# A change to a kernel

A Trainium2 kernel in raw Bass. Each change is traced through the code before it is run; then its result is given, and at the end why.

## The inputs

From the reference program:

~~~python
D_MODEL = 1024
BATCH = 1
SEQ = 512
DEPTH = 2
MIX_WIDTH = D_MODEL
M_HEADS = 4
M_HEAD_DIM = (MIX_WIDTH // 2) // M_HEADS
M_WIDTH = M_HEADS * M_HEAD_DIM
A_HEADS = 8
A_HEAD_DIM = (MIX_WIDTH - M_WIDTH) // A_HEADS
A_WIDTH = A_HEADS * A_HEAD_DIM
D_FF = 4 * D_MODEL
CONV_WIDTH = 5
M_CHUNK = 64
DILATED_PATTERNS = ((128, 1), (512, 4), (2048, 16))
BAND_BLOCK = 64
ROPE_THETA = 10000.0
NORM_EPS = 1e-6
NEG_INF = -1e30
IN_SPLITS = (M_WIDTH, M_WIDTH, M_WIDTH, M_WIDTH, 2 * M_HEADS, 2 * M_HEADS, A_WIDTH, A_WIDTH, A_WIDTH)
IN_WIDTH = 4 * M_WIDTH + 4 * M_HEADS + 3 * A_WIDTH
DEPTH_2 = 1
CTX_LEN = 256
GRID_W = 64
N_MOD = 6
EPS = 1e-6
DA_HEADS = 8
DA_QK = 64
DA_V = 2 * DA_QK
DA_QK_COLS = DA_HEADS * 2 * DA_QK
DA_WIDTH = DA_HEADS * DA_V
ROPE_FREQS = DA_QK // 4
Q_BLOCK = 128
RW_HEADS = 16
RW_HEAD = 64
RW_WIDTH = RW_HEADS * RW_HEAD
RW_W_LORA = 64
RW_A_LORA = 64
RW_G_LORA = 128
RW_SHIFT_CH = 3 * RW_WIDTH + RW_W_LORA + RW_A_LORA + RW_G_LORA
L2_EPS = 1e-12
def setup_inputs(seed=0):
    out = dict(first_inputs(seed))
    for name, value in second_inputs(seed + 1).items():
        if name != "x":
            out[name + "_2"] = value
    return out
def setup_inputs(seed=0):
    import zlib
    import numpy as np
    out = dict(_drawn_inputs(seed))
    spreads = {}
    factors = {'gate_i_b': 8.0,
     'head_norm_g': 3.387,
     'b_mod_2': 3.077,
     'norm1_g_2': 3.926,
     'q_norm_g_2': 25.964,
     'k_norm_g_2': 25.741,
     'diff_out_g_2': 39.896,
     'rw_w_up_2': 5.708,
     'rw_a_up_2': 4.034,
     'rw_ln_g_2': 54.44,
     'rw_ln_b_2': 64.0,
     'norm2_g_2': 24.112,
     'diff_lambda_2': 3.581,
     'rw_a0_2': 2.791}
    for name, (base, spread) in spreads.items():
        noise = np.random.default_rng([zlib.crc32(name.encode()), seed]).standard_normal(out[name].shape)
        drawn = base * np.exp(spread * noise) if base else spread * noise
        out[name] = jnp.asarray(drawn.astype(out[name].dtype))
    for name, factor in factors.items():
        out[name] = (out[name] * factor).astype(out[name].dtype)
    return out
~~~

## The kernel

This version passes the check below. Parts that the changes do not touch are left out, as marked.

~~~python
from contextlib import ExitStack
import concourse.bass as bass
from concourse import mybir
F32 = mybir.dt.float32
F32R = mybir.dt.float32r
U32 = mybir.dt.uint32
I32 = mybir.dt.int32
ALU = mybir.AluOpType
ACT = mybir.ActivationFunctionType
AX = mybir.AxisListType
P = 128
D = 1024
DC = D // P
S = 512
ST = S // P
DEPTH = 2
# ... lines 17 to 22 left out
NB = 512
QC = 2
# ... lines 25 to 28 left out
class Split:
    def __init__(self, hi, lo):
        self.hi, self.lo = hi, lo
    def __getitem__(self, index):
        return Split(self.hi[index], self.lo[index])
class Joined:
    def __init__(self, first, second, n):
        self.first, self.second, self.n = first, second, n
    def __getitem__(self, index):
        rows, c, cols = index
        return self.first[rows, c, cols] if c < self.n else self.second[rows, c - self.n, cols]
class SplitBlock:
    def __init__(self, ring, b):
        self.ring, self.b = ring, b
    def __getitem__(self, index):
        rows, c, cols = index
        slot = (self.b * QUARTERS + c // QC) % SPLIT_RING
        return self.ring[rows, slot, c % QC, cols]
class Plain(list):
    def __init__(self, pairs, after, wait=None):
        super().__init__(pairs)
        self.after, self.wait = after, wait
class Turns(list):
    def __init__(self, rows, wait):
        super().__init__(rows)
        self.wait = wait
class Share:
    def __init__(self, arena):
        self.arena, self.at = arena, 0
# ... lines 58 to 91 left out
def sbuf_split(ctx, nc, name, shape):
    return Split(ctx.enter_context(nc.sbuf_tensor(name + "_hi", shape, F32R)),
                 ctx.enter_context(nc.sbuf_tensor(name + "_lo", shape, F32R)))
class Chain:
    def __init__(self, eng, sem, base=0):
        self.eng, self.sem, self.base, self.n = eng, sem, base, 0
# ... lines 98 to 101 left out
class Phase:
    count = 0
    def __init__(self, nc, names):
        self.nc, self.names = nc, names
    def __enter__(self):
        Phase.count += 1
        self.sems = [self.nc.alloc_semaphore(f"{n}_{Phase.count}") for n in self.names]
# ... lines 109 to 118 left out
def load_phase(nc, loads):
    with Phase(nc, ["small_loaded"]) as (block, small_loaded):
        @block.sync
        def _(sp):
            for dst, src in loads:
                sp.dma_start(dst, src).then_inc(small_loaded, 16)
            sp.wait_ge(small_loaded, 16 * len(loads))
class NormLead(Side):
    names = ["squares_summed", "mean_ready", "root_taken", "inverse_ready", "rows_scaled", "transposed", "hi_scaled",
             "operand_ready"]
    def __init__(self, nc, T, x, xn, gain, hT):
        self.nc, self.T, self.x, self.xn, self.gain, self.hT = nc, T, x, xn, gain, hT
# ... lines 131 to 158 left out
        psum, ident = self.T["psum"], self.T["ident"]
# ... lines 160 to 173 left out
            self.nc.vector.scalar_tensor_tensor(self.hT.lo[:, c, :], self.T["psum"][:, c, :], self.gain(c),
                                                self.hT.hi[:, c, :].bitcast(F32), ALU.mult, ALU.subtract
                                                ).then_inc(self.operand_ready, 1)
# ... lines 177 to 179 left out
class MlpSide(NormLead):
    SLOTS, TILES = 2, 3 * DC
    names = NormLead.names + ["cond_loaded", "mod_loaded0", "mod_loaded1", "mod_summed", "cols_stored"]
    def __init__(self, nc, T, x, xn, gain, hT, weights, cond, cols_d):
        NormLead.__init__(self, nc, T, x, xn, gain, hT)
        self.weights, self.cond_d, self.cols_d, self.cols = weights, cond, cols_d, T["mod_cols"]
        room = T["amask"][:].rearrange("p t n -> p (t n)")
        self.slots = [room[:, i * D:(i + 1) * D] for i in range(self.SLOTS)]
        self.cond = T["tabs"][:, 0:2 * D].rearrange("p (w n) -> p w n", w=2)
        self.junk = T["tabs"][:, 2 * D:3 * D]
# ... lines 190 to 201 left out
    def scalar(self, act, chain, b, g):
# ... lines 203 to 210 left out
        if h == self.at(self.TILES - 1) + 1:
            act.wait_ge(self.mod_summed, self.sums_before(self.TILES))
            self.nc.scalar.dma_start(self.cols_d, self.cols[:]).then_inc(self.cols_stored, 16)
# ... lines 214 to 226 left out
        before = self.sums_before(m) + which
# ... lines 228 to 232 left out
class ModulatedLead(NormLead):
    names = NormLead.names + ["whole_ready"]
    def __init__(self, nc, T, x, xn, which, whole, hT):
        NormLead.__init__(self, nc, T, x, xn, None, hT)
        self.whole, self.affine = whole, T["affine"][:, which]
# ... lines 238 to 248 left out
            nc.vector.tensor_scalar(whole[:, c, :], self.T["psum"][:, c, :], affine[:, 0, c:c + 1],
                                    affine[:, 1, c:c + 1], ALU.mult, ALU.add).then_inc(self.whole_ready, 1)
# ... lines 251 to 254 left out
def gemm_phase(nc, psum, blocks, tail=None, raw_ring=RAW_RING, side=None, early=None, once=False):
    with ExitStack() as ctx:
# ... lines 257 to 270 left out
        for b, (src, groups) in enumerate(blocks):
# ... lines 272 to 283 left out
        with Phase(nc, names + (side.names if side else [])) as (block, *sems):
# ... lines 285 to 291 left out
            if side:
                side.bind(landed, *sems[own:])
# ... lines 294 to 298 left out
            def _(sp):
# ... lines 300 to 308 left out
            def _(pe):
# ... lines 310 to 343 left out
            def each(eng, which, split, chain, beside=None, ahead=None):
# ... lines 345 to 352 left out
                for b in range(len(blocks)):
                    groups = [i for i in range(len(flat)) if flat[i][0] == b]
                    for i in groups:
# ... lines 356 to 361 left out
                        _b, rows, cols, pairs, evac, e, bank = flat[i][:7]
                        if e == which and evac is not None:
# ... lines 364 to 369 left out
                            evac(chain, psum[0:rows, bank, 0:cols]).then_inc(emptied[e], 1)
# ... lines 371 to 373 left out
            def _(act):
# ... lines 375 to 393 left out
            def _(dve):
# ... lines 395 to 406 left out
            def _(pool):
# ... lines 408 to 413 left out
def hybrid_layer(nc, l, T):
    psum, ident, x = T["psum"], T["ident"], T["x"]
    cols, stats = T["cols"], T["stats"]
    I = T["in"]
# ... lines 418 to 423 left out
    qkpad = mixing.enter_context(nc.sbuf_tensor("qkpad", [P, 8, S + 4], F32))
    with ExitStack() as ctx:
        def sb(name, shape, dt=F32):
            return mixing.enter_context(nc.sbuf_tensor(name, shape, dt))
# ... lines 428 to 468 left out
        side = MixerPreparation(nc, T, x, xn, gain(0), hT, qkpad, v_ext, mo, gates, av, y, gains, params, T["tables"],
# ... lines 470 to 483 left out
        gemm_phase(nc, psum, blocks, raw_ring=2, side=side)
    room = qkpad[:].rearrange("p j n -> p (j n)")
    first_raw = [room[:, i * QC * NB:(i + 1) * QC * NB].rearrange("p (c n) -> p c n", c=QC) for i in range(4)]
    with nc.sbuf_tensor("weighted", [P, 3, 10 * P], F32) as weighted:
# ... lines 488 to 503 left out
    with ExitStack() as ctx:
        hT = sbuf_split(ctx, nc, "hT_mlp", [P, DC, S])
        uT = sbuf_split(ctx, nc, "uT", [P, HB, S])
        xn = ctx.enter_context(nc.sbuf_tensor("normed_rows", [P, ST, D], F32))
# ... lines 508 to 540 left out
        gemm_phase(nc, psum, blocks, tail=low_part, raw_ring=2,
                   side=MlpSide(nc, T, x, xn, gain(8), hT, I["w_mod"][l], T["cond_d"].to_broadcast([P, 2, D]),
                                T["cols_d"][l]))
class MixerPreparation(NormLead):
# ... lines 545 to 549 left out
    def __init__(self, nc, T, x, xn, gain, hT, qkpad, v_ext, mo, gates, av, y, gains, params, tables, aqk, part,
                 qp, rows, maxima_d):
        self.aqk, self.part, self.qp, self.rows, self.maxima_d = aqk, part, qp, rows, maxima_d
        NormLead.__init__(self, nc, T, x, xn, gain, hT)
        self.gains, self.params, self.tables = gains, params, tables
        self.qkpad, self.v_ext, self.mo, self.gates = qkpad, v_ext, mo, gates
        room = av[:].rearrange("p t n -> p (t n)")
        self.conv = room[:, 0:2 * S].rearrange("p (i n) -> p i n", i=2)
        self.lse = room[0:4, 2 * S:4 * S].rearrange("p (d n) -> p d n", d=2)
        room = y[:].rearrange("p t n -> p (t n)")
        self.G = room[0:4, 0:2 * S].rearrange("p (d n) -> p d n", d=2)
        self.E = room[0:4, 2 * S:4 * S].rearrange("p (d n) -> p d n", d=2)
        self.M = gates[0:4, 0:2, :]
# ... lines 563 to 578 left out
    def gpsimd(self, pool):
        nc = self.nc
        for to, src in self.gains:
            nc.gpsimd.dma_start(to, src).then_inc(self.gains_loaded, 16)
        for to, src in self.params:
            nc.gpsimd.dma_start(to, src).then_inc(self.params_loaded, 16)
# ... lines 585 to 589 left out
        for to, src in self.tables:
            nc.gpsimd.dma_start(to, src).then_inc(self.tables_loaded, 16)
# ... lines 592 to 687 left out
def mixer_phase(nc, T, side, qkpad, v_ext, mo, y, aqk, av, qp, rows, wt, slots, yT, weights):
    psum, ident, amask = T["psum"], T["ident"], T["amask"]
# ... lines 690 to 697 left out
    with ExitStack() as ctx:
        def sb(name, shape, dt=F32):
            return ctx.enter_context(nc.sbuf_tensor(name, shape, dt))
# ... lines 701 to 719 left out
        def weighted(n, j, lo, hi):
            d = n % 2
            first = sum(span(d, i)[1] - span(d, i)[0] for i in range(j)) - span(d, j)[0]
# ... lines 723 to 728 left out
        with Phase(nc, names) as (
# ... lines 730 to 741 left out
            def _(sp):
# ... lines 743 to 747 left out
                for to, src in weights:
                    sp.dma_start(to, src).then_inc(weights_loaded, 16)
                sp.wait_ge(weights_loaded, 16 * len(weights))
            @block.gpsimd
            def _(pool):
# ... lines 753 to 756 left out
            def _(pe):
# ... lines 758 to 773 left out
                def memory_values(n):
# ... lines 775 to 778 left out
                    for t in range(ST):
                        src = list(range(0, t + 1)) if d == 0 else list(range(t, ST))
# ... lines 781 to 841 left out
            def _(dve):
# ... lines 843 to 942 left out
            def _(act):
# ... lines 944 to 1026 left out
CT = CTX // P
N_ALL = CTX + S
# ... lines 1029 to 1038 left out
PEER_HEADS, N_KEYS, TOPK = 8, 128, 16
SLOTS = PEER_HEADS * TOPK
RING = 6
def modulation_phase(nc, T, x, xn, sb):
    I, psum, affine, gate_rows, ident = T["in"], T["psum"], T["affine"], T["gate_rows"], T["ident"]
    cols = sb("mod_cols_sb", [P, DEPTH, 4, DC])
    X0, C0, X1, X2 = range(4)
    ctx_rows, fg, diag = sb("ctx_rows", [P, CT, D]), sb("fg", [P, D]), sb("gate_diag", [P, 2, DC, P])
    bcol, gn, modc = sb("bcol", [P, 6, DC]), sb("gn", [P, 2, DC]), sb("modc", [P, 6, DC])
    gcol = sb("gate_cols", [P, 2, DC])
    ones, st, st6 = sb("ones_all", [P, P]), sb("final_stats", [P, 4, ST]), sb("norm_stats", [P, 4, AT])
    names = ["cols_loaded", "fg_loaded", "ctx_loaded", "small_loaded", "ones_set", "squares_summed", "mean_ready",
             "root_taken", "inverse_ready", "x_final", "norm_squares", "norm_mean", "norm_root", "norm_inverse",
             "rows_scaled", "gate_columns", "gate_diagonal", "gate_spread", "gate_taken", "vec_step"]
    with Phase(nc, names) as (block, cols_loaded, fg_loaded, ctx_loaded, small_loaded, ones_set, squares_summed,
                              mean_ready, root_taken, inverse_ready, x_final, norm_squares, norm_mean, norm_root,
                              norm_inverse, rows_scaled, gate_columns, gate_diagonal, gate_spread, gate_taken,
                              vec_step):
        def tile(t):
# ... lines 1058 to 1072 stand in the diff
            nc.gpsimd.tensor_tensor(gcol[:, 0, :], cols[:, 0, X1, :], bcol[:, 2, :], ALU.add).then_inc(gate_columns, 1)
            nc.gpsimd.tensor_tensor(gcol[:, 1, :], cols[:, 1, X2, :], bcol[:, 5, :], ALU.add).then_inc(gate_columns, 1)
            for k in range(2):
                pool.wait_ge(gate_columns, k + 1)
                nc.gpsimd.tensor_tensor(diag[:, k], ident[:].rearrange("p (c n) -> p c n", c=1).to_broadcast([P, DC, P]),
                                        gcol[:, k, :].rearrange("p (c n) -> p c n", n=1).to_broadcast([P, DC, P]),
                                        ALU.mult).then_inc(gate_diagonal, 1)
        @block.scalar
        def _(act):
# ... lines 1082 to 1098 left out
        def _(dve):
            chain = Chain(dve, vec_step)
            def final_norm():
# ... lines 1102 to 1105 left out
                nc.vector.tensor_scalar(st[:, 3, :], st[:, 0, :], 1.0 / D, EPS, ALU.mult, ALU.add
# ... lines 1107 to 1110 left out
                dve.wait_ge(fg_loaded, 16)
                for t in range(ST):
                    nc.vector.scalar_tensor_tensor(x[:, t, :], x[:, t, :], st[:, 2, t:t + 1], fg[:], ALU.mult, ALU.mult
                                                   ).then_inc(x_final, 1)
            def norm_rows():
                dve.wait_ge(norm_squares, AT)
                nc.vector.tensor_scalar(st6[:, 3, :], st6[:, 0, :], 1.0 / D, EPS, ALU.mult, ALU.add
# ... lines 1118 to 1124 left out
            def take_gate(i):
                k, half = divmod(i, 2)
                dve.wait_ge(gate_spread, i + 1)
                nc.vector.tensor_copy(gate_rows[:, k, half * NB:(half + 1) * NB], psum[:, i, :]).then_inc(gate_taken, 1)
            def columns():
                dve.wait_ge(cols_loaded, 16 * DEPTH)
                dve.wait_ge(small_loaded, 48)
                for q, (l, kind, m) in enumerate(((0, X0, 0), (1, X0, 1), (0, C0, 0), (1, C0, 1), (0, X2, 3),
                                                  (1, X1, 4))):
                    ins = nc.vector.tensor_tensor(modc[:, q, :], cols[:, l, kind, :], bcol[:, m, :], ALU.add)
# ... lines 1135 to 1146 left out
        def _(pe):
# ... lines 1148 to 1156 left out
class HeadNorm(Side):
# ... lines 1158 to 1164 left out
    def __init__(self, nc, T, q, k, room, sq, loaded):
        self.nc, self.ident, self.sq = nc, T["ident"], sq
        self.jobs = [(q, t, t + CT, 0) for t in range(ST)] + [(k, t, t, 1) for t in range(AT)]
        self.tmp = room[:, 0:2 * D].rearrange("p (i n) -> p i n", i=2)
        self.tabs = room[:, 2 * D:2 * D + 4 * AT * 64].rearrange("p (w s t e) -> p w s t e", w=2, s=2, t=AT)
        end = 2 * D + 4 * AT * 64
        self.ss = room[:, end:end + 64].rearrange("p (i n) -> p i n", i=4)
        self.ropes, self.gains = loaded
# ... lines 1173 to 1176 left out
    def turns(self, n, half):
        src, t, pos, w = self.jobs[n]
        rows = [(src[:, t, (4 * half + c) * P:(4 * half + c + 1) * P], self.ident[:]) for c in range(4)]
        return Turns(rows, lambda pe: pe.wait_ge(self.rows_ready, n + 1))
    def turned(self, n, half):
        src, t, pos, w = self.jobs[n]
# ... lines 1183 to 1190 left out
    def square(self, act, n):
        src, t, pos, w = self.jobs[n]
# ... lines 1193 to 1195 left out
        self.nc.scalar.activation(self.sq[:], src[:, t, :], ACT.Square).then_inc(self.row_squared, 1)
# ... lines 1197 to 1218 left out
    def scale(self, dve, chain, n):
        nc = self.nc
        src, t, pos, w = self.jobs[n]
        g3 = src[:, t, :].rearrange("p (g e) -> p g e", e=64)
# ... lines 1223 to 1226 left out
        nc.vector.tensor_tensor(g3, g3, inverse.rearrange("p (g o) -> p g o", o=1).to_broadcast([P, 16, 64]), ALU.mult
# ... lines 1228 to 1231 left out
        C = self.tabs[:, w, 0, pos:pos + 1, :].to_broadcast([P, 16, 64])
        nc.vector.tensor_tensor(self.tmp[:, 0, :].rearrange("p (g e) -> p g e", e=64), g3, C, ALU.mult)
    def rotate(self, dve, chain, n):
        nc = self.nc
        src, t, pos, w = self.jobs[n]
        row = src[:, t, :]
        for half in range(2):
            o4 = self.tmp[:, 1, :].rearrange("p (g a h f) -> p g a h f", g=16, a=2, h=2)[:, :, :, half, :]
            i4 = row.rearrange("p (g a h f) -> p g a h f", g=16, a=2, h=2)[:, :, :, 1 - half, :]
            S4 = self.tabs[:, w, 1, pos, :].rearrange("p (o a h f) -> p o a h f", o=1, a=2, h=2)[
                :, :, :, half, :].to_broadcast([P, 16, 2, 16])
# ... lines 1243 to 1246 left out
class ModulatedHeads(HeadNorm):
# ... lines 1248 to 1252 left out
    def __init__(self, nc, T, q, k, room, sq, loaded, xn, whole, hT, x_to, hT_to, table_loads, lam):
        HeadNorm.__init__(self, nc, T, q, k, room, sq, loaded)
        self.psum, self.affine, self.xn, self.whole, self.hT = T["psum"], T["affine"], xn, whole, hT
        self.x_to, self.hT_to, self.table_loads = x_to, hT_to, table_loads
        self.lam_rows, self.lam_prod = lam[:, 0:256], lam[:, 256:384]
        self.lam_two = lam[:, 384:388].rearrange("p (a b) -> p a b", a=2)
        self.lam_neg = lam[:, 388:389]
    def bind(self, landed, *sems):
        HeadNorm.bind(self, landed, *sems[:-15])
        (self.transposed, self.whole_ready, self.hi_scaled, self.operand_ready, self.ctx_high, self.ctx_ready,
         self.x_spilled, self.hT_spilled, self.tables_loaded, self.lam_products, self.lam_sums, self.lam_exps,
# ... lines 1264 to 1269 stand in the diff
            nc.gpsimd.dma_start(dst, src).then_inc(self.tables_loaded, 16)
        for c in range(DC):
            pool.wait_ge(self.whole_ready, c + 1)
            nc.gpsimd.dma_start(self.hT_to[:, c, :], self.whole[:, c, CTX:]).then_inc(self.hT_spilled, 16)
# ... lines 1274 to 1348 left out
def diff_attention_phase(nc, T, qT, kT, v, neg, qp, oa, sq, gates_d, weights):
    psum, ident = T["psum"], T["ident"]
    SCALE = DA_QK ** -0.5
    UNITS = DA_HEADS * ST
    with ExitStack() as ctx:
        def sb(name, shape, dt=F32):
            return ctx.enter_context(nc.sbuf_tensor(name, shape, dt))
# ... lines 1356 to 1364 left out
        with Phase(nc, names) as (block, scores0_ready, scores1_ready, max0_taken, max1_taken, probs0_ready,
# ... lines 1366 to 1377 left out
            def _(sp):
                sp.dma_start(gates_d, T["gate_rows"][:]).then_inc(gates_spilled, 16)
                sp.wait_ge(gates_spilled, 16)
                for to, src in weights:
                    sp.dma_start(to, src).then_inc(weights_loaded, 16)
                sp.wait_ge(weights_loaded, 16 * len(weights))
            @block.gpsimd
            def _(pool):
# ... lines 1386 to 1393 left out
            def _(pe):
# ... lines 1395 to 1428 left out
            def _(dve):
# ... lines 1430 to 1437 left out
                def weights(u):
# ... lines 1439 to 1463 left out
            def _(act):
# ... lines 1465 to 1486 left out
class MixerSpill(Side):
# ... lines 1488 to 1491 left out
    def __init__(self, nc, R, zt, lo2, lora, gd, loads, heads):
        self.nc, self.R, self.zt, self.lo2, self.lora, self.gd = nc, R, zt, lo2, lora, gd
        self.loads = loads
        self.oa, self.sq, self.og, self.oaT_d, self.ident = heads
        self.tiles = [(b, self.OWN[g], R["zr_d"][4 * b + g], S) for b in range(2) for g in range(4)]
        for which, to in enumerate(("zk_d", "zv_d")):
            self.tiles += [(2 + 2 * which + b, 2 * g + 1, R[to][4 * b + g], N_ALL) for b in range(2) for g in range(4)]
# ... lines 1499 to 1535 left out
    def gpsimd(self, pool):
        nc, R = self.nc, self.R
        for dst, src in self.loads:
            nc.gpsimd.dma_start(dst, src).then_inc(self.constants_loaded, 16)
        for n in ("wb", "wk", "wq", "wV"):
            nc.gpsimd.memset(R[n][:], 0.0).then_inc(self.zeroed, 1)
        for n, (b, g, to, width) in enumerate(self.tiles):
            self.landed(pool, b, g)
            nc.gpsimd.dma_start(to, self.slot(n)).then_inc(self.slot_spilled[n % self.SLOTS], 16)
            if n < DA_HEADS:
                self.landed(pool, n // 4, self.HEAD_AT[n % 4])
                nc.gpsimd.dma_start(self.oaT_d[:, n, :].rearrange("p (i q) -> p i q", i=ST), self.turned(n)
# ... lines 1548 to 1558 left out
    def scalar(self, act, chain, b, g):
        nc, lo2, lora = self.nc, self.lo2, self.lora
# ... lines 1561 to 1565 left out
        if (b, g) == (6, 2):
            self.landed(act, 6, 1)
            nc.scalar.activation(lora[0:64, :], lo2[0:64, 0, :], ACT.Tanh)
            nc.scalar.copy(lora[64:P, :], lo2[64:P, 0, :])
# ... lines 1570 to 1576 stand in the diff
    EVEN, ODD = 0, 1
    LO, HI = (0, 512), (512, N_ALL)
    MERGE = 3
    orders = [list(range(NCH)), list(range(CCH - 1, -1, -1)) + list(range(NCH - 1, CCH - 1, -1))]
# ... lines 1581 to 1585 left out
    wBT, wbt, wkt, Cc, Dd = R["wBT"], R["wbt"], R["wkt"], R["C"], R["D"]
    wS, wP, wW, wN, pl = R["wS"], R["wP"], R["wW"], R["wN"], R["pl"]
    bonus, rk, rows, yb, sq, ob = R["bonus"], R["rk"], R["rows"], R["yb"], R["sq"], R["ob"]
# ... lines 1589 to 1594 left out
    def wide4(ap):
        return ap.rearrange("p c (o t) -> p c o t", o=1).to_broadcast([P, 4, 2, L_CH])
    def level(d, lv):
        return cst["level"][:, d, lv, :].bitcast(U32).rearrange("p (c h t) -> p c h t", c=1, h=2).to_broadcast(
            [P, 4, 2, L_CH])
    def strict(d):
        return cst["strict_wide"][:, d, :].rearrange("p (c h t) -> p c h t", c=1, h=2).to_broadcast([P, 4, 2, L_CH])
    def incl(d):
        return cst["incl"][:, d, :].rearrange("p (c t) -> p c t", c=1).to_broadcast([P, 4, L_CH])
# ... lines 1604 to 1606 left out
        return 1 + u % 3
    def two(ap, u, c):
        return ap[:, u % 2, c:c + 2].rearrange("p c t -> p (c t)")
    def slot_of(ap, u):
        return ap[:, u % 2]
    def batch(b):
        return slice(4 * b, 4 * b + 4)
    def stages(i):
        build = i if 0 <= i < UNITS else None
        scan = i - 1 if 0 <= i - 1 < UNITS else None
        prep = i + 1 if 0 <= i + 1 < UNITS else None
        norm = (i + 2) // 2 if i % 2 == EVEN and (i + 2) // 2 < DC else None
        tile = i // 2 if i % 2 == EVEN and 0 <= i < UNITS else None
        final = (i - MERGE) // 2 if i % 2 == ODD and i >= MERGE else None
# ... lines 1621 to 1626 left out
    def solve_step(k):
        lv, j = divmod(k - 3, 6)
        return lv + 1, j // 3, j % 3
    names = ["rk_loaded", "v_loaded", "up_loaded", "ob_stored0", "ob_stored1",
             "lora_up", "gram_b", "gram_k", "b_turned", "k_turned", "u_ready", "z_ready", "w_ready", "n_ready",
             "s_ready", "y_ready", "norm_sums", "bonus_sums", "v_turned", "rows_turned", "mean_ready", "var_ready",
# ... lines 1633 to 1638 left out
             "normed", "inverse_ready", "ln_inverse", "scaled", "added", "ob_ready", "pads_zero", "weights_loaded"]
    with Phase(nc, names) as (
            block, rk_loaded, v_loaded, up_loaded, ob_stored0, ob_stored1,
            lora_up, gram_b, gram_k, b_turned, k_turned, u_ready, z_ready, w_ready, n_ready,
            s_ready, y_ready, norm_sums, bonus_sums, v_turned, rows_turned, mean_ready, var_ready,
# ... lines 1644 to 1649 left out
            normed, inverse_ready, ln_inverse, scaled, added, ob_ready, pads_zero, weights_loaded):
        ob_stored = (ob_stored0, ob_stored1)
        @block.gpsimd
        def _(pool):
# ... lines 1654 to 1657 left out
        def _(sp):
            for g in range(DC + MERGE):
                if g >= MERGE:
                    f = g - MERGE
                    if f == DC - 1:
# ... lines 1663 to 1672 stand in the diff
                        sp.wait_ge(r_ready, 2 * g)
                        sp.wait_ge(rk_ready, g)
                    sp.dma_start(zk[:], R["zk_d"][g]).then_inc(rk_loaded, 16)
                    sp.dma_start(zr[:], R["zr_d"][g]).then_inc(rk_loaded, 16)
                    if g:
                        sp.wait_ge(lora_up, 8 * g)
                    sp.dma_start(up[:], I["rw_up"][g]).then_inc(up_loaded, 16)
                    if g:
                        sp.wait_ge(v_turned, 3 * g)
                        sp.wait_ge(bonus_ready, g)
# ... lines 1683 to 1690 stand in the diff
                g, d = divmod(u, 2)
                if k < 3:
                    b = k
                    pe.wait_ge(wb_ready, 2 * u + 2)
# ... lines 1695 to 1733 left out
            def fill(k, u):
                b, which = divmod(k - 3, 3)
# ... lines 1736 to 1746 left out
                elif which == 1:
# ... lines 1748 to 1801 left out
            def lora_product(k, u):
# ... lines 1803 to 1805 left out
                if k == 0:
# ... lines 1807 to 1809 left out
                    elif g >= 2:
                        pe.wait_ge(ob_ready, g - 1)
# ... lines 1812 to 1817 left out
            def tile_product(k, g, u):
                if k == 9:
# ... lines 1820 to 1822 left out
                    nc.tensor.matmul(psum[:, 7, :], cst["ones"][:], rk[:], start=True, stop=True
                                     ).then_inc(bonus_sums, 1)
# ... lines 1825 to 1846 left out
            def final_product(k, g, u):
                if k == 9:
# ... lines 1849 to 1851 left out
                    elif g == DC - 1:
                        pe.wait_ge(ob_ready, g)
# ... lines 1854 to 1867 left out
                elif k == 19:
                    pe.wait_ge(ln_root, g + 1)
                    nc.tensor.matmul(psum[:, 7, :], gup[:, g, :], gd[:], start=True, stop=True).then_inc(gate_ready, 1)
# ... lines 1871 to 1888 left out
        def _(act):
# ... lines 1890 to 2006 left out
        def _(dve):
# ... lines 2008 to 2075 left out
            def prepare(k, u):
# ... lines 2077 to 2123 left out
                elif k == 22:
# ... lines 2125 to 2128 left out
            def bonuses(k, g):
                if k == 6:
                    dve.wait_ge(rk_loaded, 32 * (g + 1))
                    nc.vector.scalar_tensor_tensor(rk[:], zr[:], prm[:, g, 6:7], zk[:, CTX:], ALU.mult, ALU.mult
                                                   ).then_inc(rk_ready, 1)
                else:
                    dve.wait_ge(bonus_sums, g + 1)
# ... lines 2136 to 2139 left out
            def norms(k, g):
# ... lines 2141 to 2143 left out
                elif k in NORM_AT:
# ... lines 2145 to 2147 left out
                elif k == 35:
                    dve.wait_ge(inverse_ready, 3 * g + 3)
                    nc.vector.tensor_tensor(kk[:], kr[:], nrm[:], ALU.mult).then_inc(kk_ready, 1)
            def finals(k, g):
                if k == 10:
                    dve.wait_ge(rows_turned, g + 1)
                    nc.vector.tensor_copy(yb[:], psum[:, 7, :]).then_inc(yb_ready, 1)
                elif k == 13:
                    dve.wait_ge(mean_ready, g + 1)
                    dve.wait_ge(yb_ready, g + 1)
                    nc.vector.scalar_tensor_tensor(yb[:], psum[:, 7, :], -1.0 / 64, yb[:], ALU.mult, ALU.add
                                                   ).then_inc(centred, 1)
                elif k == 14:
                    dve.wait_ge(centred, g + 1)
                    nc.vector.tensor_tensor(sq[:], yb[:], yb[:], ALU.mult).then_inc(sq_ready, 1)
                elif k in (18, 20):
# ... lines 2164 to 2167 left out
                elif k == 21:
                    dve.wait_ge(ln_inverse, 2 * g + 2)
                    nc.vector.tensor_tensor(yb[:], yb[:], sq[:], ALU.mult).then_inc(normed, 1)
                elif k == 23:
                    dve.wait_ge(normed, g + 1)
                    nc.vector.tensor_scalar(yb[:], yb[:], prm[:, g, 7:8], prm[:, g, 8:9], ALU.mult, ALU.add
                                            ).then_inc(scaled, 1)
                elif k == 25:
                    dve.wait_ge(scaled, g + 1)
                    nc.vector.tensor_tensor(yb[:], yb[:], bonus[:, g % 2, :], ALU.add).then_inc(added, 1)
                elif k == 27:
                    dve.wait_ge(added, g + 1)
                    dve.wait_ge(gate_ready, g + 1)
                    if g >= 2:
                        dve.wait_ge(ob_stored[g % 2], 16 * (g // 2))
                    nc.vector.tensor_tensor(ob[:, g % 2, :], yb[:], psum[:, 7, :], ALU.mult).then_inc(ob_ready, 1)
            for i in ITERATIONS:
                build, scanned, prep, norm, tile, final = stages(i)
                for k in range(SLOTS_):
                    if build is not None:
                        solve(k, build)
                    if scanned is not None and k % 3 == 2 and k < SLOTS_ - 1:
                        state(k // 3, scanned)
# ... lines 2191 to 2204 left out
class MergeOperands(Side):
    STAGE = 4
    TURNED_AT = {(0, 1): (0,), (0, 2): (1,), (0, 3): (2,), (1, 0): (3,), (1, 1): (4,), (1, 2): (5,), (1, 3): (6,),
                 (2, 0): (7,), (4, 0): (8, 9), (4, 1): (10, 11), (4, 2): (12, 13), (4, 3): (14, 15),
# ... lines 2209 to 2216 stand in the diff
        self.chunk_loaded = sems[:self.STAGE]
# ... lines 2218 to 2236 stand in the diff
        if n == 2 * DC:
            self.landed(act, 3, 3)
        self.nc.scalar.copy(self.operands[(n // DC) % 2].hi[:, n % DC, :], self.source(n)).then_inc(self.hi_split, 1)
    def low(self, dve, n):
        dst = self.operands[(n // DC) % 2]
# ... lines 2242 to 2244 left out
    def operand(self, pe, b, c):
        first = {0: 0, 4: DC, 6: 2 * DC, 8: 3 * DC}
        if b in first:
            pe.wait_ge(self.lo_split, first[b] + c + 1)
# ... lines 2249 to 2257 left out
    def vector(self, dve, chain, b, g):
        for n in self.TURNED_AT.get((b, g), ()):
            self.low(dve, DC + n)
        if (b, g) == (7, 3):
            dve.wait_ge(self.kept_loaded, 16 * len(self.kept))
# ... lines 2263 to 2285 left out
def rope_constants():
# ... lines 2287 to 2292 left out
    for a, pos in enumerate((tok // 64, tok % 64)):
# ... lines 2294 to 2299 left out
def peer_phases(nc, T, x, out):
    with ExitStack() as ctx:
        def sb(name, shape, dt=F32):
            return ctx.enter_context(nc.sbuf_tensor(name, shape, dt))
# ... lines 2304 to 2310 left out
class Search:
    AHEAD = 2
    def __init__(self, nc, T, qT, sel, gate, sb):
        self.nc, self.psum, self.qT, self.sel, self.gate = nc, T["psum"], qT, sel, gate
        self.keys = sb("keys", [P, 2 * PEER_HEADS, N_KEYS])
        self.iota = sb("iota16", [P, TOPK])
        self.loads = [(self.keys[:], T["in"]["peer_keys"]), (self.iota[:], T["in"]["iota16"])]
        self.sc = sb("key_scores", [P, 2, N_KEYS])
        self.top = sb("top_val", [P, 2, TOPK])
        self.topi = sb("top_pos", [P, 2, TOPK], U32)
        self.topf = sb("top_posf", [P, 2, TOPK])
        self.cand = sb("cand", [P, TOPK * TOPK])
        self.best = sb("best", [P, 2, TOPK])
        self.besti = sb("best_pos", [P, TOPK], U32)
        self.hi = sb("pos_hi", [P, 2, TOPK], U32)
        self.hif = sb("pos_hif", [P, 2, TOPK])
        self.pick = sb("pick", [P, TOPK, TOPK])
        self.found = sb("found", [P, 2, TOPK])
        self.den = sb("gate_den", [P, 2, 2])
# ... lines 2330 to 2350 left out
    def top_of_head(self, chain, h):
        first = self.top[:, 0, :].rearrange("p (a o) -> p a o", o=1).to_broadcast([P, TOPK, TOPK])
        second = self.top[:, 1:2, :].to_broadcast([P, TOPK, TOPK])
# ... lines 2354 to 2384 left out
def expert_phase(nc, T, x, h, hT, search, sel, gate, out, sb):
    I, psum, ident, stats = T["in"], T["psum"], T["ident"], T["stats"]
# ... lines 2387 to 2406 left out
    with Phase(nc, [f"row_landed{i}" for i in range(RB)] + [f"wq_landed{i}" for i in range(WR)] +
# ... lines 2408 to 2440 left out
        def _(sp):
# ... lines 2442 to 2447 left out
            for to, src in search.loads:
                sp.dma_start(to, src).then_inc(keys_landed, 16)
# ... lines 2450 to 2456 left out
        def _(pool):
# ... lines 2458 to 2468 left out
        def _(dve):
# ... lines 2470 to 2536 left out
                chain.after(nc.vector.tensor_tensor(xt[:], acc, T["gate_rows"][:, 1, :], ALU.mult))
# ... lines 2538 to 2558 left out
        def _(act):
# ... lines 2560 to 2637 left out
        def _(pe):
# ... lines 2639 to 2745 left out
def second_block_program(nc, T, out):
    I, psum, ident, x = T["in"], T["psum"], T["ident"], T["x"]
    hT_d, oaT_d, obT_d = (nc.dram_tensor(n, [P, DC, S], F32, kind="Internal").ap()
                          for n in ("hT_spill", "oaT_spill", "obT_spill"))
    x_d = nc.dram_tensor("x_spill", [P, ST, D], F32, kind="Internal").ap()
    gates_d = nc.dram_tensor("gate_spill", [P, 2, D], F32, kind="Internal").ap()
    z_d = {n: nc.dram_tensor(f"z{n}_spill", [DC, P, w], F32, kind="Internal").ap()
           for n, w in (("r", S), ("k", N_ALL), ("v", N_ALL))}
    def scope():
        s = ExitStack()
        def sb(name, shape, dt=F32):
            return s.enter_context(nc.sbuf_tensor(name, shape, dt))
        return s, sb
    top, sbt = scope()
    lora = sbt("lora", [P, N_ALL])
    gd = sbt("gd", [P, S])
    arena = sbt("arena", [P, 13656])
    with ExitStack() as stage:
        def sb(name, shape, dt=F32):
            return stage.enter_context(nc.sbuf_tensor(name, shape, dt))
# ... lines 2766 to 2787 left out
        with ExitStack() as att:
            def sba(name, shape, dt=F32):
                return att.enter_context(nc.sbuf_tensor(name, shape, dt))
# ... lines 2791 to 2829 left out
            first_raw = T["gate_rows"][:].rearrange("p i (c n) -> p i c n", c=QC)
            first_raw = [first_raw[:, i] for i in range(2)]
# ... lines 2832 to 2836 left out
        R = {"cst": cst, "prm": share.take([DC, 10]), "up": share.take([2, 2, P]), "gup": share.take([DC, P]),
# ... lines 2838 to 2845 left out
        with ExitStack() as proj:
            def sbp(name, shape, dt=F32):
                return proj.enter_context(nc.sbuf_tensor(name, shape, dt))
            zt = sbp("z_ring", [P, MixerSpill.SLOTS, N_ALL])
            lo2 = sbp("lo2", [P, 2, N_ALL])
            spill = MixerSpill(nc, R, zt, lo2, lora, gd, loads, (oa, da_sq, og, oaT_d, ident))
            def shifted(j, dst, first):
                def evac(ch, acc):
                    n = dst.shape[1]
                    if j < 24 and first:
# ... lines 2856 to 2862 left out
            def channels(first, dst, tiles, with_ctx):
                def groups(w):
                    res = []
                    for i in range(tiles):
                        j = first + i
# ... lines 2868 to 2875 left out
            def with_heads(groups, first):
                def both(w):
                    g, r = groups(w), [spill.head_turns(first + j) for j in range(4)]
# ... lines 2879 to 2885 left out
            gemm_phase(nc, psum, blocks, raw_ring=2, side=spill, early=first_raw)
    with ExitStack() as rw:
        def sb(name, shape, dt=F32):
            return rw.enter_context(nc.sbuf_tensor(name, shape, dt))
# ... lines 2890 to 2903 left out
        R["X"], R["U"] = (room[:, i * W_:(i + 1) * W_].rearrange("p (c h t) -> p c h t", c=NCH, h=2) for i in range(2))
        R["rk"], R["yb"] = (room[:, i * S:(i + 1) * S] for i in (6, 7))
        R["bonus"], R["ob"], R["sq"] = sb("bonus", [P, 2, S]), sb("ob", [P, 2, S]), sb("sq", [P, S])
        room2 = T["gate_rows"][:].rearrange("p t d -> p (t d)")
# ... lines 2908 to 2915 stand in the diff
            return mg.enter_context(nc.sbuf_tensor(name, shape, dt))
        first = sbuf_split(mg, nc, "merge_operand", [P, DC, S])
        second = sbuf_split(mg, nc, "merge_other", [P, DC, S])
        zg = sb("zg", [P, 2 * DC, S])
# ... lines 2920 to 2927 stand in the diff
                         lambda ch, acc, j=j: nc.scalar.activation(zg[:, 4 * b + j, :], acc, ACT.Sigmoid), "a")
                        for j in range(4)]
            return groups
        def branch(b, which):
            def groups(w):
# ... lines 2933 to 2940 left out
                source = first if which else second
# ... lines 2942 to 2944 left out
        def project(half):
            def groups(w):
                def evac(t):
                    def f(ch, acc):
                        o = x[:, t, half * NB:(half + 1) * NB]
                        ch.after(nc.vector.tensor_tensor(mt[:, 1, :], acc,
                                                         T["gate_rows"][:, 0, half * NB:(half + 1) * NB], ALU.mult))
                        return nc.vector.tensor_tensor(o, o, mt[:, 1, :], ALU.add)
                    return f
                return [(P, NB, [(second[:, c, t * P:(t + 1) * P], w[:, c, :]) for c in range(DC)], evac(t), "v")
# ... lines 2955 to 2960 left out
        gemm_phase(nc, psum, blocks, raw_ring=2, side=side, early=first_raw, once=True)
    peer_phases(nc, T, x, out)
def program(nc, I, consts, out):
    with ExitStack() as ctx:
        def sb(name, shape, dt=F32):
            return ctx.enter_context(nc.sbuf_tensor(name, shape, dt))
        T = {"in": I, "psum": ctx.enter_context(nc.psum_tensor("psum", [P, BANKS, 512], F32)),
             "rwc_names": [n[4:] for n in I if n.startswith("rwc_")]}
        T["x"] = sb("x", [P, ST, D])
# ... lines 2970 to 2972 left out
        with ExitStack() as first:
            def sbf(name, shape, dt=F32):
                return first.enter_context(nc.sbuf_tensor(name, shape, dt))
# ... lines 2976 to 2979 left out
            for i, name in enumerate(TABS):
# ... lines 2981 to 2983 left out
            T["cols"] = sbf("cols", [P, 16])
# ... lines 2985 to 2988 left out
            T["cols_d"] = nc.dram_tensor("mod_cols_spill", [DEPTH, P, 4 * DC], F32, kind="Internal").ap()
            T["cond_d"] = nc.dram_tensor("cond_rows", [1, 2, D], F32, kind="Internal").ap()
            cond = sbf("cond", [P, 2 * DC])
            T["tables"] = [(T[n][:], a) for n, a in consts.items() if n != "ident"]
            with Phase(nc, ["x_loaded", "ident_loaded", "ones_set", "cond_loaded", "cond_opened", "cond_stored"]) as (
                    block, x_loaded, ident_loaded, ones_set, cond_loaded, cond_opened, cond_stored):
                @block.gpsimd
                def _(pool):
# ... lines 2997 to 3002 left out
                def _(act):
# ... lines 3004 to 3006 left out
                def _(sp):
# ... lines 3008 to 3013 left out
                def _(dve):
# ... lines 3015 to 3018 left out
        T["gate_rows"] = sb("gate_rows", [P, 2, D])
# ... lines 3020 to 3022 left out
def lay_out(v):
# ... lines 3024 to 3030 left out
    def cols(g):
# ... lines 3032 to 3091 left out
    arrays, I, C = {}, {}, {}
# ... lines 3093 to 3100 left out
~~~

## The check

Each version is built for the chip and then run in the instruction-level simulator with its race detector on. The run must end, and the outputs must be finite and agree with the reference within bounds. A version can fail by a data race, a semaphore race, a deadlock, NaN or inf, wrong values, a read of memory that it has not written, or a refusal by the build. The simulator fills memory that was never written with NaN and refuses most reads of bytes that still belong to an earlier tile. The race detector takes semaphore waits and drains, with what follows from them, as order. Queue order serves between TensorE's matmuls and transposes, except in the row-tile case below; on another engine it does not order a compute instruction's write after an earlier compute instruction's read, whatever the distance. It also counts as data races, when nothing orders them, two engines on one PSUM bank and 32-partition quadrant, reads included; two matmuls from different row tiles of one tiling mode into one bank and quadrant; and two Pool instructions in which different Q7 cores both read or both write the same 16 partitions, the cores being counted from each operand's start partition. A wait on an engine's compute instruction covers its earlier compute instructions. Most reads of SBUF or PSUM bytes last written under another tensor's name are refused, padding included.

## Change 1, to the kernel above

~~~diff
--- before.py
+++ after.py
@@ -1058,15 +1058,15 @@
             return ctx_rows[:, t, :] if t < CT else x[:, t - CT, :]
         @block.sync
         def _(sp):
-            sp.dma_start(fg[:], I["final_g"].to_broadcast([P, D])).then_inc(fg_loaded, 16)
             sp.dma_start(ctx_rows[:], I["ctx"]).then_inc(ctx_loaded, 16)
-            for l in range(DEPTH):
-                sp.dma_start(cols[:, l].rearrange("p k c -> p (k c)"), T["cols_d"][l]).then_inc(cols_loaded, 16)
-            sp.dma_start(bcol[:], I["b_mod"]).then_inc(small_loaded, 16)
-            sp.dma_start(gn[:, 0, :], I["norm1_g_2"]).then_inc(small_loaded, 16)
-            sp.dma_start(gn[:, 1, :], I["norm2_g_2"]).then_inc(small_loaded, 16)
         @block.gpsimd
         def _(pool):
+            nc.gpsimd.dma_start(fg[:], I["final_g"].to_broadcast([P, D])).then_inc(fg_loaded, 16)
+            for l in range(DEPTH):
+                nc.gpsimd.dma_start(cols[:, l].rearrange("p k c -> p (k c)"), T["cols_d"][l]).then_inc(cols_loaded, 16)
+            nc.gpsimd.dma_start(bcol[:], I["b_mod"]).then_inc(small_loaded, 16)
+            nc.gpsimd.dma_start(gn[:, 0, :], I["norm1_g_2"]).then_inc(small_loaded, 16)
+            nc.gpsimd.dma_start(gn[:, 1, :], I["norm2_g_2"]).then_inc(small_loaded, 16)
             nc.gpsimd.memset(ones[:], 1.0).then_inc(ones_set, 1)
             pool.wait_ge(cols_loaded, 16 * DEPTH)
             pool.wait_ge(small_loaded, 48)
@@ -1264,6 +1264,7 @@
          self.lam_taken, self.lam_ready, self.qp_zero) = sems[-15:]
     def gpsimd(self, pool):
         nc = self.nc
+        pool.wait_ge(self.transposed, 5)
         nc.gpsimd.dma_start(*self.x_to).then_inc(self.x_spilled, 16)
         pool.wait_ge(self.x_spilled, 16)
         for dst, src in self.table_loads:
@@ -1570,7 +1571,7 @@
         if (b, g) == (6, 3):
             self.landed(act, 6, 3)
             nc.scalar.activation(self.gd[:], lo2[:, 1, CTX:], ACT.Sigmoid)
-def rwkv_phase(nc, T, R, lora, gd, ob_d, weights):
+def rwkv_phase(nc, T, R, lora, gd, ob_d, weights, chunks, last_stored):
     psum, ident, cst = T["psum"], T["ident"], R["cst"]
     I = T["in"]
     UNITS = 2 * DC
@@ -1663,10 +1664,12 @@
                         sp.wait_ge(u_ready, 15 * UNITS)
                         sp.wait_ge(z_ready, 15 * UNITS)
                         sp.wait_ge(y_back, 12 * UNITS)
-                        for to, src in weights:
+                        sp.wait_ge(bonus_sums, DC)
+                        for to, src in weights + chunks:
                             sp.dma_start(to, src).then_inc(weights_loaded, 16)
                     sp.wait_ge(ob_ready, f + 1)
-                    sp.dma_start(ob_d[:, f, :], ob[:, f % 2, :]).then_inc(ob_stored[f % 2], 16)
+                    sp.dma_start(ob_d[:, f, :], ob[:, f % 2, :]).then_inc(
+                        last_stored if f == DC - 1 else ob_stored[f % 2], 16)
                 if g < DC:
                     if g:
                         sp.wait_ge(k_ready, 2 * g)
@@ -1683,8 +1686,8 @@
                     sp.dma_start(zv[:, L_CH:], R["zv_d"][g]).then_inc(v_loaded, 16)
                     sp.dma_start(zv[:, 0:L_CH], R["zv_d"][g, :, N_ALL - L_CH:]).then_inc(v_loaded, 16)
             for s_ in range(2):
-                sp.wait_ge(ob_stored[s_], 16 * (DC // 2))
-            sp.wait_ge(weights_loaded, 16 * len(weights))
+                sp.wait_ge(ob_stored[s_], 16 * (DC // 2 - s_))
+            sp.wait_ge(weights_loaded, 16 * len(weights + chunks))
         @block.tensor
         def _(pe):
             def solve(k, u):
@@ -2209,8 +2212,9 @@
                  (6, 0): (16,), (6, 1): (17,), (6, 2): (18,), (6, 3): (19,), (7, 0): (20,), (7, 1): (21,),
                  (7, 2): (22,), (7, 3): (23,)}
     names = [f"chunk_loaded{i}" for i in range(STAGE)] + ["kept_loaded", "hi_split", "lo_split"]
-    def __init__(self, nc, operands, stage, merged, sources, kept):
+    def __init__(self, nc, operands, stage, first, merged, sources, kept, stored):
         self.nc, self.operands, self.stage, self.merged = nc, operands, stage, merged
+        self.first, self.stored = first, stored
         self.sources, self.kept = sources, kept
     def bind(self, landed, *sems):
         self.landed = landed
@@ -2218,19 +2222,27 @@
         self.kept_loaded, self.hi_split, self.lo_split = sems[self.STAGE:]
     def gpsimd(self, pool):
         nc = self.nc
-        for n in range(3 * DC):
-            if n >= self.STAGE:
+        for n in range(len(self.first), 3 * DC):
+            k = n - len(self.first)
+            if k >= self.STAGE:
                 pool.wait_ge(self.lo_split, n - self.STAGE + 1)
-            nc.gpsimd.dma_start(self.stage[:, n % self.STAGE, :], self.sources[n // DC][:, n % DC, :]
-                                ).then_inc(self.chunk_loaded[n % self.STAGE], 16)
+            if n == 3 * DC - 1:
+                pool.wait_ge(self.stored, 16)
+            nc.gpsimd.dma_start(self.stage[:, k % self.STAGE, :], self.sources[n // DC][:, n % DC, :]
+                                ).then_inc(self.chunk_loaded[k % self.STAGE], 16)
             if n == DC:
                 for to, what in self.kept:
                     nc.gpsimd.dma_start(to, what).then_inc(self.kept_loaded, 16)
     def source(self, n):
-        return self.stage[:, n % self.STAGE, :] if n < 3 * DC else self.merged[:, n % DC, :]
+        if n < len(self.first):
+            return self.first[n]
+        return self.stage[:, (n - len(self.first)) % self.STAGE, :] if n < 3 * DC else self.merged[:, n % DC, :]
     def high(self, act, n):
-        if n < 3 * DC:
-            act.wait_ge(self.chunk_loaded[n % self.STAGE], 16 * (n // self.STAGE + 1))
+        if n < len(self.first):
+            pass
+        elif n < 3 * DC:
+            i, k = divmod(n - len(self.first), self.STAGE)
+            act.wait_ge(self.chunk_loaded[k], 16 * (i + 1))
         else:
             k = n - 3 * DC
             self.landed(act, 6 + k // 4, k % 4)
@@ -2908,8 +2920,10 @@
         R["C"] = room2[:, 0:2 * (XCH + 1) * L_CH].rearrange("p (i c t) -> p i c t", i=2, t=L_CH)
         R["D"] = sb("D_wide", [P, 2, XCH + 1, L_CH])
         first_raw = [room[:, i * QC * NB:(i + 1) * QC * NB].rearrange("p (c n) -> p c n", c=QC) for i in range(3)]
+        last_stored = nc.alloc_semaphore("last_ob_stored")
+        first_chunks = [(R["rk"], hT_d[:, 0, :]), (room2[:, 1152:1152 + S], hT_d[:, 1, :])]
         rwkv_phase(nc, T, R, lora, gd, obT_d, [(to, I["w_in_2"][12][:, i * QC:(i + 1) * QC, :])
-                                                  for i, to in enumerate(first_raw)])
+                                                  for i, to in enumerate(first_raw)], first_chunks, last_stored)
     top.close()
     with ExitStack() as mg:
         def sb(name, shape, dt=F32):
@@ -2920,8 +2934,8 @@
         m = sb("merged", [P, DC, S])
         mt = sb("merge_tmp", [P, 2, S])
         stage = sb("merge_stage", [P, MergeOperands.STAGE, S])
-        side = MergeOperands(nc, (first, second), stage, m, (hT_d, oaT_d, obT_d),
-                             [(x[:], x_d), (T["gate_rows"][:], gates_d)])
+        side = MergeOperands(nc, (first, second), stage, [to for to, _ in first_chunks], m, (hT_d, oaT_d, obT_d),
+                             [(x[:], x_d), (T["gate_rows"][:], gates_d)], last_stored)
         def open_gate(b):
             def groups(w):
                 return [(P, S, [(w[:, c, j * P:(j + 1) * P], first[:, c, :]) for c in range(DC)],
~~~

### Trace

1. The hunks in order.
 - `modulation_phase`: the loads of `fg`, `cols`, `bcol`, `gn` move from sync to the Pool queue, with the same semaphores and amounts.
 - `ModulatedHeads.gpsimd`: a new `pool.wait_ge(self.transposed, 5)` stands before the x spill.
 - `rwkv_phase`: new parameters `chunks` and `last_stored`; a new wait `bonus_sums >= DC`; chunk loads into `R["rk"]` and `room2[:, 1152:1664]`; the f=7 store increments `last_stored`; the end waits change.
 - `MergeOperands`: chunks 0 and 1 come from `first`, the stage index becomes `k = n - 2`, and n=23 waits for `stored`.
 - `second_block_program`: allocates `last_ob_stored`, builds `first_chunks` and passes both on.

2. Do the moved loads keep their counts? `cols_loaded` gets 2×16=32 and is waited at `16 * DEPTH` = 32. `small_loaded` gets 3×16=48 and is waited at 48. `fg_loaded` gets 16 and is waited at 16. The loads precede Pool's own waits, so Pool cannot block them. `I["final_g"].to_broadcast` repeats only a source, and the Trainium skill (DMA page) permits a repeated source and lets Pool issue plain DMAs. No dtype changes. This closes.

3. Can `transposed >= 5` hang? The lead turns DC=8 chunks, `psum[:, c, :]` for c=0..7, into eight banks. The PE increment lines are left out. The printed Pool work after the wait is the x spill, the table loads and the hT spill. The wait only delays those, and no printed line makes the first transposes depend on them. There is no printed cycle.

4. Is `rk` free when chunk 0 lands? `first_raw` covers `room` columns 0..3071 (three of QC*NB=1024). `rk` is `i=6`, columns 3072..3583, and `yb` is 3584..4095. The regions are disjoint. `rk` is written at `bonuses` k=6 and read by `nc.tensor.matmul(psum[:, 7, :], cst["ones"][:], rk[:]...).then_inc(bonus_sums, 1)`. One increment per g over eight g makes 8, and sync waits for DC=8 at g=10. The last matmul is complete and the vector writes precede it. The wait sits before the f=7 store, and nothing printed on the bonus path needs that store. This closes.

5. Is `room2[:, 1152:1664]` free? `room2` has 2*1024=2048 columns. `R["C"]` takes `2 * (XCH + 1) * L_CH` columns. With L_CH=64 that equals 1152 if XCH=8; the definition of XCH is left out, but 1152 fits that form exactly. The view runs to 1664, in bounds. `gate_rows` was spilled to `gates_d` in the attention phase with its wait. No printed line contradicts this.

6. Semaphore counts of the stores. `ob_stored[0]` gets f=0,2,4,6: 64, waited at 16*(4-0)=64. `ob_stored[1]` gets f=1,3,5: 48, waited at 16*(4-1)=48. Vector at g=7 waits `ob_stored[1] >= 16*3` = 48, met by f=1,3,5. At g=6 it waits 48 on parity 0, met by f=0,2,4. `weights_loaded` gets 3+2=5 increments of 16, waited at 80. This closes.

7. Stage ring in the merge. n=2 gives k=0, slot 0, no wait; n=5 gives k=3, slot 3. n=6 gives k=4, slot 0, and waits `lo_split >= 3`, meaning chunks 0..2 are split; slot 0 held chunk 2. n=12 gives k=10, slot 2, wait 9, and the slot held chunk 8. n=23 gives k=21, slot 1, wait 20, and the slot held chunk 19. `high(23)` has i=5, k=1 and waits `chunk_loaded[1] >= 96`; slot 1 serves k=1,5,9,13,17,21, six loads, 96. Successive loads of one slot are separated by a `lo_split` wait, so no semaphore mixing arises.

8. Does the kept reload overwrite chunks 0 and 1 too early? `kept` writes all of `x` and `gate_rows` after n=8, where Pool has waited `lo_split >= 5`. Chunks 0 and 1 are then read by both `high` and `low`. Their bytes keep the persistent tensors' names `x` (through `room`) and `gate_rows`, so no renamed read appears. The loads were awaited by sync before the phase ended. This closes.

9. Is `obT_d[:, 7, :]` read after its store? n=23 is source 2, column 7, and Pool waits `stored >= 16` first. The DRAM side closes.

10. What about the SBUF side of that store? It reads `ob[:, 1, :]`, where `R["ob"]` is `sb("ob", [P, 2, S])` in the `rw` stack. The previous end wait `ob_stored[s_] >= 64` covered it. Now nothing printed in the phase waits for it. `rw` then closes, `top.close()` follows, and `mg` allocates over the same space. The Trainium skill's DMA page says that landing is known only from the full completion semaphore; sync's waits on other stores do not cover this one, and issue order is not completion order.

11. Is anything written there before n=23? Offsets are counted after the persistent tensors. `top` holds lora 3072 + gd 2048 + arena 54624 = 59744 bytes, so `ob` lies above that, after several left-out `rw` tensors and `bonus`. Merge tensors: first 0..32767, second to 65535, zg to 98303, merged to 114687, merge_tmp to 118783, stage to 126975, then raw ring and split ring. `second` is written from chunk 8. `zg` is written in the gate blocks. The stage is loaded from n=2 and the weight rings are filled in block 0. All these come before the only wait on `last_stored`, at n=23, which follows `lo_split >= 20`, near group (4,1). A place in late-written bytes of `merged` or `merge_tmp`, or above every ring, would be ordered. The exact offset of `ob` is left out. A block-end barrier or engine drain does not show that this sync-queue DMA has finished reading.

12. Weighing: the counts, the stage ring and the new sources hold. The exposed access is the last store's read of `ob[:, 1, :]` against early merge-phase writes into freed space. Most possible offsets fall under tensors written early. The forecast is a data race, with some doubt because the address is not printed.

Verdict before the run: it fails with a data race (chance of passing: 36 in 100).

### Result

The version failed with a data race.

~~~text
RaceCondition: Single-core race (core 0)
WRITE(w_split10_lo) without proper synchronization with prior op READ(ob) that updates last_ob_stored to 16, but this WRITE only waited on last_ob_stored >= 0 since its last clear or decrement (2016 increments before that are not counted). The prior op is SDMA packets on HWDGE queue of SP (qSPDynamicHW) engines 0,1,2,3,4,5,6,7,8,9,10,11,12,13,14,15 (#327 on engine 0).
Prior Instruction I-12219 :  SP DMACopy wait:S[ob_ready_10]>=8 out=[dt.float32@obT_spill_set+3584:[[4096, 128], [1, 512]]] in=[dt.float32@ob_set+512:[[1024, 128], [1, 512]]] queue=qSPDynamicHW mode=Copy oob_is_err=True cce_op=AluOpType.bypass single_packet=False ant_dge_precooked=True  update:S[last_ob_stored]+=16
Current Instruction I-25371 : DVE TensorTensor wait:S[hi_ready_11]>=3 out=[dt.float32r@w_split10_lo_set+2048:[[6144, 128], [1, 1024]]] in=[dt.float32@x_set+2048:[[4096, 128], [1, 1024]], dt.float32@w_split10_hi_set+2048:[[6144, 128], [1, 1024]]] op=AluOpType.subtract  update:S[lo_ready_11]++1
~~~

## Trying a fix

Steps 10 and 11 found it: I-12219 reads `ob_set+512`, slot 1, and I-25371 overwrites those bytes as `w_split10_lo`, having waited `last_ob_stored >= 0`. The last row needs a source outside freed space; `yb`, in `x`, serves if Pool waits `stored` before `kept`.

~~~diff
--- before.py
+++ after.py
@@ -1669,5 +1669,5 @@
                             sp.dma_start(to, src).then_inc(weights_loaded, 16)
                     sp.wait_ge(ob_ready, f + 1)
-                    sp.dma_start(ob_d[:, f, :], ob[:, f % 2, :]).then_inc(
+                    sp.dma_start(ob_d[:, f, :], yb[:] if f == DC - 1 else ob[:, f % 2, :]).then_inc(
                         last_stored if f == DC - 1 else ob_stored[f % 2], 16)
                 if g < DC:
@@ -2184,5 +2184,6 @@
                     if g >= 2:
                         dve.wait_ge(ob_stored[g % 2], 16 * (g // 2))
-                    nc.vector.tensor_tensor(ob[:, g % 2, :], yb[:], psum[:, 7, :], ALU.mult).then_inc(ob_ready, 1)
+                    nc.vector.tensor_tensor(yb[:] if g == DC - 1 else ob[:, g % 2, :], yb[:], psum[:, 7, :], ALU.mult
+                                            ).then_inc(ob_ready, 1)
             for i in ITERATIONS:
                 build, scanned, prep, norm, tile, final = stages(i)
@@ -2227,5 +2228,5 @@
             if k >= self.STAGE:
                 pool.wait_ge(self.lo_split, n - self.STAGE + 1)
-            if n == 3 * DC - 1:
+            if n == DC:
                 pool.wait_ge(self.stored, 16)
             nc.gpsimd.dma_start(self.stage[:, k % self.STAGE, :], self.sources[n // DC][:, n % DC, :]
~~~

The last product stays in `yb`, columns 3584 to 4095 of `x`, clear of the early weights and chunk 0. The printed merge code first overwrites them through `kept`, after the moved wait; n=23 follows on the same queue. Counts and space are unchanged, and the store is already issued, so the wait cannot block. A left-out reader of `ob`, or a hidden second race, is the remaining risk and looks small. Chance of passing: 85 in 100.

The patched version passed the check.

The run confirms that the patched lines pass together; no hunk was run alone, and the patched version was not run on a chip. The patch cures the fault: tile 7 now lies in `x`, which outlives `rw`. The word "needs" in the try was too strong: a wait for 16 on `last_stored` at the end of the phase would also put the reuse of `ob` after the store, as the earlier end wait did; that was not run. It gives up the overlap of that store with the Pool loads from n=8 to n=22; chunk 8's own load stands behind the wait too, though only the `kept` loads need it there.

## Why change 1 failed

The rule that decides the case is the check's: a write must be ordered after an earlier DMA's read of the same bytes. The Trainium skill's DMA page agrees that only the full completion count shows a DMA finished. In the earlier kernel the end wait of 64 on both `ob_stored` semaphores covered the f=7 store before `rw` freed `ob`. A chip is exposed too: late source reads would store weight bits in `obT_d`; not run.

The trace in hindsight. Step 10 decided it, and step 11 listed the early writers. The recounts that hold are 64 and 48 in step 6, 96 in step 7 and 59744 bytes in step 11. The result settles the open place of `ob` as far as the case needs it: slot 1 shares bytes with `w_split10_lo`, and the reported write had waited for no count of `last_ob_stored`. That "Most possible offsets fall under tensors written early" was a guess; the run shows it only for the place that `ob` has. Step 5 rested on the left-out XCH and step 3 on left-out increments; the patched version keeps both the wait on `transposed` and the chunk load into `room2[:, 1152:1152 + S]`, and it passed.

To carry over. When a DMA's completion wait moves from the end of one phase into a later one, check both ends: every later write to its source bytes, also through a tensor allocated over a closed scope, must be ordered after its read, and every later access of its destination after its write.
